# A change to a kernel

A Trainium2 kernel in raw Bass. Each change is traced through the code before it is run; then its result is given, and at the end why.

## The inputs

From the reference program:

~~~python
D_MODEL = 1024
BATCH = 1
SEQ = 2048
DEPTH = 1
HEAD_DIM = 64
CONV_HEADS = 6
CONV_DIM = CONV_HEADS * HEAD_DIM
FOURIER_HEADS = 4
FOURIER_DIM = FOURIER_HEADS * HEAD_DIM
POOL_WINDOWS = (2, 4, 8, 16)
POOL_GROUPS = len(POOL_WINDOWS)
POOL_GROUP_DIM = 96
POOL_DIM = POOL_GROUPS * POOL_GROUP_DIM
MIX_DIM = CONV_DIM + FOURIER_DIM + POOL_DIM
IN_PROJ_DIM = 3 * CONV_DIM + FOURIER_DIM + POOL_DIM
CONV_WIDTH = 3
D_FF = ((8 * D_MODEL // 3 + 255) // 256) * 256
EPS = 1e-6
kernel_name = "hybrid_conv_fourier_pool_encoder"
_drawn_inputs = setup_inputs
def setup_inputs(seed: int = 0) -> dict:
    key = jax.random.key(seed)
    ks = jax.random.split(key, 16)
    f32 = jnp.float32
    nrm = lambda k, shape, fan: jax.random.normal(k, shape, f32) * (fan ** -0.5)
    return {
        "x": jax.random.normal(ks[0], (BATCH, SEQ, D_MODEL), f32),
        "g_mix": 1.0 + 0.02 * jax.random.normal(ks[1], (DEPTH, D_MODEL), f32),
        "w_in": nrm(ks[2], (DEPTH, D_MODEL, IN_PROJ_DIM), D_MODEL),
        "w_conv": nrm(ks[3], (DEPTH, CONV_WIDTH, CONV_DIM), CONV_WIDTH),
        "w_fourier": nrm(ks[4], (DEPTH, FOURIER_HEADS, HEAD_DIM, HEAD_DIM), HEAD_DIM),
        "w_pool": nrm(ks[5], (DEPTH, POOL_GROUPS, POOL_GROUP_DIM, POOL_GROUP_DIM), POOL_GROUP_DIM),
        "pool_scale": 1.0 + 0.02 * jax.random.normal(ks[6], (DEPTH, POOL_DIM), f32),
        "w_out": nrm(ks[7], (DEPTH, MIX_DIM, D_MODEL), MIX_DIM),
        "g_ffn": 1.0 + 0.02 * jax.random.normal(ks[8], (DEPTH, D_MODEL), f32),
        "w1": nrm(ks[9], (DEPTH, D_MODEL, D_FF), D_MODEL),
        "w3": nrm(ks[10], (DEPTH, D_MODEL, D_FF), D_MODEL),
        "w2": nrm(ks[11], (DEPTH, D_FF, D_MODEL), D_FF),
        "g_final": 1.0 + 0.02 * jax.random.normal(ks[12], (D_MODEL,), f32),
    }
def setup_inputs(seed=0):
    import zlib
    import numpy as np
    out = dict(_drawn_inputs(seed))
    spreads = {}
    factors = {'g_mix': 2.682, 'pool_scale': 19.852, 'g_ffn': 20.891, 'g_final': 24.031}
    for name, (base, spread) in spreads.items():
        noise = np.random.default_rng([zlib.crc32(name.encode()), seed]).standard_normal(out[name].shape)
        drawn = base * np.exp(spread * noise) if base else spread * noise
        out[name] = __import__('jax').numpy.asarray(drawn.astype(out[name].dtype))
    for name, factor in factors.items():
        out[name] = (out[name] * factor).astype(out[name].dtype)
    return out
~~~

## The kernel

This version passes the check below. Parts that the changes do not touch are left out, as marked.

~~~python
import concourse.bass as bass
from concourse import mybir
from contextlib import ExitStack
P = 128
S = 2048
D = 1024
KT = D // P
NB = S // 512
CT = 3
FT = 2
CONV = CT * P
FOUR = FT * P
# ... lines 13 to 16 left out
R1 = 16
EPS = 1e-6
PAD = 8
# ... lines 20 to 31 left out
    def sem(self, name):
        return self.stack.enter_context(self.nc.semaphore(name))
    def block(self):
        return self.stack.enter_context(self.nc.Block())
def mm3(nc, out, terms):
    last = len(terms) - 1
    for n, ((a_hi, a_lo), (b_hi, b_lo)) in enumerate(terms):
# ... lines 39 to 42 left out
def split_lo(nc, out, whole, hi):
    return nc.vector.tensor_tensor(out, whole, hi.bitcast(F32), ALU.subtract)
# ... lines 45 to 61 left out
AT_POOL = AT_X + 20 * K
# ... lines 63 to 71 left out
AT_W13 = AT_XFA + 32 * K
def stage_ab(nc, t, m, block, ident, ps, uf):
    BT = 4
    NT = 14
    LASTB = NB - 1
    TILES_Z = NT * NB
    HALO = 2 * PAD
    PW = HALO + 512 + PAD
    OW = 512 + PAD
    STEPS = 3
    F_TILES = range(2, 8)
# ... lines 83 to 91 stand in the diff
    wconv, invw, invcnt, edge, ss, rstd, consts, pscale = place(
        nc, AT_SMALL + 512, ("wconv", [P, CT, 3]), ("invw", [P, CT]), ("invcnt", [P, CT, 2 * PAD]),
        ("edge", [P, 2 * PAD]), ("ss", [P, 2]), ("rstd", [P, 2]), ("consts", [P, 2]),
        ("pscale", [P, CT]))
    xT = [place(nc, at, *pair(f"xT{s}", [P, KT, 512])) for s, at in enumerate((AT_R0, AT_R1))]
    w_hi, w_lo, w_raw = place(nc, AT_W, *pair("w", [P, 3, KT, P]), ("w_raw", [P, 3, KT, P]))
    x_in, xn, g_b = place(nc, AT_X, ("x_in", [P, 2, D]), ("xn", [P, 2, D]), ("g_b", [P, D]))
    pb, sums, pooled = place(nc, AT_POOL, ("pb", [P, CT, PW]), ("sums", [P, 2, PW]), ("pooled", [P, CT, OW]))
    pr_hi, pr_lo = place(nc, AT_PR, *pair("pr", [P, CT, OW]))
    X, ub, bb = place(nc, AT_CONV, ("X", [P, 514]), ("ub", [P, CT, 516]), ("bb", [P, CT, 514]))
    wp_hi, wp_lo = place(nc, AT_WP, *pair("wp", [P, CT, CT * P]))
    (yp,) = place(nc, AT_YP, ("yp", [P, CT, OW]))
    wp_raw, dft, wf = place(nc, AT_G3, ("wp_raw", [P, CT, CT * P]), ("dft", [P, 2, P]), ("wf", [P, FT, P]))
    m_hi, m_lo, us_hi, us_lo, tw_raw, tw_hi, tw_lo, ab_hi, ab_lo, g = place(
        nc, AT_R0, *pair("m", [P, FT, 3 * P]), *pair("us", [P, 2, FT, P]), ("tw_raw", [P, 2, 2, P]),
        *pair("tw", [P, 2, 2, P]), *pair("ab", [P, 2, FT, 3 * P]), ("g", [P, 2, 2, FT, P]))
    (g3,) = place(nc, AT_X, ("g3", [P, MB, FT, P]))
    g3_hi, g3_lo, t16, t16_hi, t16_lo = place(
        nc, AT_G3, *pair("g3s", [P, 2, CH, P]), ("t16", [P, 64]), *pair("t16", [P, 64]))
    wo = [place(nc, at, *pair(f"wo{e}", [P, KT, 512])) for e, at in enumerate((AT_R0, AT_R1))]
    c_ld, x_c_ld = m.sem("a_c_ld"), m.sem("a_x_c_ld")
    t16_ld = m.sem("a_t16_ld")
    x_ld = [m.sem(f"a_x_ld{i}") for i in range(2)]
# ... lines 115 to 121 stand in the diff
        m.sem(f"a_{n}") for n in ("consts", "sq", "ms", "rstd", "xn", "tr", "xhi", "xlo"))
    whi_done, wlo_done = m.sem("a_whi"), m.sem("a_wlo")
    z_mm = m.sem("a_z_mm")
    act_ev, dve_ev = m.sem("a_act_ev"), m.sem("a_dve_ev")
    tap0, tap1, tap2, conv_done, carried = (m.sem(f"a_{n}") for n in ("tap0", "tap1", "tap2", "conv", "carried"))
    pstep, pool_done = m.sem("a_pstep"), m.sem("a_pool")
    wph, wpl, prh, prl, p_mm, p_ev = (m.sem(f"a_{n}") for n in ("wph", "wpl", "prh", "prl", "p_mm", "p_ev"))
    mix_mm, mhi, mlo = m.sem("f_mix_mm"), m.sem("f_mhi"), m.sem("f_mlo")
    ush, usl, twh, twl = (m.sem(f"f_{n}") for n in ("ush", "usl", "twh", "twl"))
    f1_mm, abh, abl, f2_mm, g_ev = (m.sem(f"f_{n}") for n in ("f1_mm", "abh", "abl", "f2_mm", "g_ev"))
    t16h, t16l, g3h, g3l, f3_mm, f3_ev = (m.sem(f"f_{n}") for n in ("t16h", "t16l", "g3h", "g3l", "f3_mm", "f3_ev"))
    def h_tile(G):
        return G % NT >= 5 and (G % NT - 5) % 3 == 1
# ... lines 135 to 138 left out
    def w_dest(G):
        if G < TILES_Z:
            return w_hi[:, G % 3, :, :], w_lo[:, G % 3, :, :]
        e, j = divmod(G - TILES_Z, 4)
        return tuple(x[:, 2 * j:2 * j + 2, :] for x in wo[e])
    def w_src(G):
        raw = w_raw[:, G % 3, :, :]
        return raw if G < TILES_Z else raw.rearrange("p a b -> p (a b)").rearrange("p (k d) -> p k d", k=2)
    def w_free(engine, G):
        if G < TILES_Z:
            if G >= 3:
                engine.wait_ge(z_mm, G - 2)
        elif G == TILES_Z:
            engine.wait_ge(f2_mm, R1)
            engine.wait_ge(g_ev, R1)
            for s in range(2):
                engine.wait_ge(g_st[s], 16 * R1 // 2)
        elif G == TILES_Z + 4:
            engine.wait_ge(z_mm, TILES_Z)
    def next_tile(b, k):
        return BT * (b + 1) + (k - 2) // 3 if b < LASTB and k in (2, 5, 8, 11) else None
    def steps_of(b, k):
        return [STEPS * (k - F_TILES[0]) + j for j in range(STEPS)] if b == LASTB and k in F_TILES else []
    def chunks_of(b, k):
        return F3_TILES.get(k, ()) if b == LASTB else ()
    pieces = [(j, r // P, r % P, r - 96 * j, n) for j in range(4)
              for r, n in ([(0, 96)], [(96, 32), (128, 64)], [(192, 64), (256, 32)], [(288, 96)])[j]]
    NC = 5 + 2 * FT + len(pieces)
    @block.sync
    def _(sp):
        def x_load(n):
            if n >= 2:
                sp.wait_ge(xn_done, n - 1)
            sp.dma_start(x_in[:, n % 2, :], x_v[n, :, :]).then_inc(x_ld[n % 2], 16)
        def w_load(G):
            if G >= 3:
                sp.wait_ge(wlo_done, G - 2)
            if G < TILES_Z:
                k = G % NT
                col = 3 * CONV + k * P
                if k >= 5:
                    q, r = divmod(k - 5, 3)
                    col = (CONV, 2 * CONV, 0)[r] + q * P
                src = w_v[:, :, col:col + P]
            else:
                e, j = divmod(G - TILES_Z, 4)
                rows = (slice(0, 2), slice(2, 6, 3), slice(6, 8), slice(3, 5))[j]
# ... lines 186 to 198 stand in the diff
        sp.wait_ge(zeroed, 1)
        for h in range(2 * FT):
            lane = slice(64 * (h % 2), 64 * (h % 2) + 64)
            sp.dma_start(wf[lane, h // 2, lane], t["w_fourier"][0, h, :, :]).then_inc(c_ld, 16)
        for j, tile, p0, r0, n in pieces:
            sp.dma_start(wp_raw[p0:p0 + n, tile, 96 * j:96 * j + 96], t["w_pool"][0, j, r0:r0 + n, :]
                         ).then_inc(c_ld, 16)
        x_load(4)
        def tw_load(n):
            if n >= 2:
                sp.wait_ge(twl, n - 1)
            sp.dma_start(tw_raw[:, n % 2, :, :], t["tw"][:, n, :, :]).then_inc(tw_ld[n % 2], 16)
        for G in range(TILES_Z):
            b, k = divmod(G, NT)
            w_load(G + 3)
            if b < LASTB and k in (0, 3, 6, 9):
                n = BT * (b + 1) + k // 3 + 1
                if n < TILES:
                    x_load(n)
            if b == LASTB and k == 1:
                sp.wait_ge(z_mm, NT * LASTB)
                tw_load(0)
                tw_load(1)
            for s in steps_of(b, k):
                if s + 2 < R1:
                    tw_load(s + 2)
                if s >= 2:
                    n = s - 2
                    sp.wait_ge(g_ev, n + 1)
                    sp.dma_start(t["g"][:, n, :], g[:, n % 2, :, :, :].rearrange("p i c x -> p (i c x)")
                                 ).then_inc(g_st[n % 2], 16)
            if b == LASTB and k == 8:
# ... lines 231 to 243 stand in the diff
                t0 = 512 * b - PAD
                sp.dma_start(t["yd"][:, CT:2 * CT, t0 + c0:t0 + c1], yp[:, :, c0:c1]).then_inc(py_st, 16)
            if k >= 5 and (k - 5) % 3 == 2:
                q = (k - 5) // 3
                sp.wait_ge(conv_done, CT * b + q + 1)
                c0, c1 = (1 if b == 0 else 0), (513 if b == LASTB else 512)
                t0 = 512 * b - 1
                sp.dma_start(t["yd"][:, q, t0 + c0:t0 + c1], X[:, c0:c1]).then_inc(cy_st, 16)
        for G in range(TILES_Z + 3, TILES_Z + 8):
            w_load(G)
    @block.gpsimd
    def _(pool):
        nc.gpsimd.memset(consts[:, 0:1], -0.5)
        nc.gpsimd.memset(consts[:, 1:2], EPS).then_inc(consts_set, 1)
        pool.wait_ge(consts_set, 1)
        for n in range(TILES):
            s = slice(n % 2, n % 2 + 1)
            pool.wait_ge(sq_done, n + 1)
            nc.gpsimd.tensor_tensor(ss[:, s], ss[:, s], consts[:, 1:2], ALU.add).then_inc(ms_done, 1)
            pool.wait_ge(ms_done, n + 1)
            if n >= 2:
                pool.wait_ge(xn_done, n - 1)
            nc.gpsimd.tensor_tensor(rstd[:, s], ss[:, s], consts[:, 0:1], ALU.pow).then_inc(rstd_done, 1)
    @block.scalar
    def _(act):
        def square(n):
            act.wait_ge(x_ld[n % 2], 16 * (n // 2 + 1))
            if n >= 2:
                act.wait_ge(tr_done, n - 1)
                act.wait_ge(rstd_done, n - 1)
            nc.scalar.activation(xn[:, n % 2, :], x_in[:, n % 2, :], ACT.Square, scale=D ** -0.5,
                                 accum_out=ss[:, n % 2:n % 2 + 1]).then_inc(sq_done, 1)
        def x_hi(n):
            b, j = divmod(n, BT)
            act.wait_ge(tr_done, n + 1)
            if j == 0 and b >= 2:
                act.wait_ge(z_mm, NT * (b - 1))
# ... lines 281 to 284 left out
        def w_split(G):
            act.wait_ge(w_ld[G % 3], 16 * (G // 3 + 1))
            w_free(act, G)
            nc.scalar.activation(w_dest(G)[0], w_src(G), ACT.Copy).then_inc(whi_done, 1)
# ... lines 289 to 291 left out
        uf_v = uf[:, :, :].rearrange("p c (n r) -> p r c n", r=R1)
# ... lines 293 to 296 left out
        def step(s):
            if s < R1:
# ... lines 299 to 301 left out
                for c in range(FT):
                    ins = nc.scalar.activation(ab_hi[:, s % 2, c, :], ps[:, 2 * (s % 2) + c, 0:3 * P],
                                               ACT.Copy)
                ins.then_inc(abh, 1)
                if s + 2 < R1:
                    us(s + 2)
                act.wait_ge(tw_ld[s % 2], 16 * (s // 2 + 1))
                nc.scalar.activation(tw_hi[:, s % 2, :, :], tw_raw[:, s % 2, :, :], ACT.Copy).then_inc(twh, 1)
            if s >= 2:
                n = s - 2
                act.wait_ge(f2_mm, n + 1)
                if n >= 2:
                    act.wait_ge(g_st[n % 2], 16 * (n // 2))
# ... lines 315 to 331 stand in the diff
                                 ).then_inc(f3_ev, 1)
        square(0)
        square(1)
        w_split(0)
        act.wait_ge(x_c_ld, 32)
        for n in range(BT):
            x_hi(n)
            if n + 2 < BT:
                square(n + 2)
            if n == 0:
                w_split(1)
        act.wait_ge(c_ld, 16 * NC)
        nc.scalar.activation(wp_hi[:, :, :], wp_raw[:, :, :], ACT.Copy).then_inc(wph, 1)
# ... lines 345 to 350 stand in the diff
                act.wait_ge(mix_mm, 1)
                for c in range(FT):
                    nc.scalar.activation(m_hi[:, c, P:3 * P], ps[:, c, 0:2 * P], ACT.Copy)
                    ins = nc.scalar.activation(m_hi[:, c, 0:P], ps[:, c, P:2 * P], ACT.Copy, scale=-1.0)
                ins.then_inc(mhi, 1)
# ... lines 356 to 363 stand in the diff
                    act.wait_ge(act_ev, evacuated(G)[1])
                    us(0)
                    us(1)
            elif k < 5:
                i = k - 2
                act.wait_ge(init, 1)
                if b:
                    act.wait_ge(pool_done, CT * (b - 1) + i + 1)
                evac(G, pb[:, i, HALO:HALO + 512])
            else:
                q, r = divmod(k - 5, 3)
                n = CT * b + q
                W = 513 if b == LASTB else 512
                if r == 0:
                    if n:
                        act.wait_ge(cy_st, 16 * n)
                    evac(G, X[:, 0:512])
                elif r == 2:
                    act.wait_ge(dve_ev, n + 1)
                    nc.scalar.activation(X[:, 0:W], ub[:, q, 0:W], ACT.Copy, scale=wconv[:, q, 0:1]
                                         ).then_inc(tap0, 1)
# ... lines 385 to 391 stand in the diff
                w = OW if b == LASTB else 512
                nc.scalar.activation(pr_hi[:, :, 0:w], pooled[:, :, 0:w], ACT.Copy).then_inc(prh, 1)
            if k in (8, 9):
                if k == 8 and b:
                    act.wait_ge(py_st, 16 * b)
                for o in ((0, 1), (2,))[k - 8]:
                    act.wait_ge(p_mm, CT * b + o + 1)
                    nc.scalar.activation(yp[:, o, 0:512], ps[:, 2 + o % 2, :], ACT.Copy,
                                         scale=pscale[:, o:o + 1]).then_inc(p_ev, 1)
                if b == LASTB and k == 9:
                    act.wait_ge(p_mm, CT * NB + 1)
                    for o in range(CT):
# ... lines 404 to 415 stand in the diff
        uf_v = uf[:, :, :].rearrange("p c (n r) -> p r c n", r=R1)
        def norm(n):
            dve.wait_ge(rstd_done, n + 1)
            nc.vector.scalar_tensor_tensor(out=xn[:, n % 2, :], in0=x_in[:, n % 2, :],
                                           scalar=rstd[:, n % 2:n % 2 + 1], in1=g_b[:, :], op0=ALU.mult,
                                           op1=ALU.mult).then_inc(xn_done, 1)
        def x_lo(n):
            b, j = divmod(n, BT)
            dve.wait_ge(xhi_done, n + 1)
            for i in range(2):
                sel = (slice(None), slice(4 * i, 4 * i + 4), slice(j * P, (j + 1) * P))
                ins = split_lo(nc, xT[b % 2][1][sel], ps[:, i, :].rearrange("p (k t) -> p k t", k=4),
                               xT[b % 2][0][sel])
            ins.then_inc(xlo_done, 1)
        def w_split(G):
            dve.wait_ge(whi_done, G + 1)
            split_lo(nc, w_dest(G)[1], w_src(G), w_dest(G)[0]).then_inc(wlo_done, 1)
        steps = [0]
        def chain(ins):
# ... lines 435 to 441 stand in the diff
                lo, hi = margin, E - margin
                for p0, p1 in parts:
                    chain(nc.vector.tensor_tensor(dst[p0:p1, lo:hi], src[p0:p1, lo - by:hi - by],
                                                  src[p0:p1, lo + by:hi + by], ALU.add))
            whole = [(0, P)]
# ... lines 447 to 462 stand in the diff
                    scalar=invw[p0:p1, i:i + 1], in1=U[p0:p1, PAD:E - PAD], op0=ALU.mult,
                    op1=ALU.subtract))
                if b in (0, LASTB):
                    e, c0 = (0, HALO) if b == 0 else (1, HALO + 512 - PAD)
                    ed = edge[p0:p1, e * PAD:(e + 1) * PAD]
                    chain(nc.vector.tensor_tensor(ed, w[p0:p1, c0:c0 + PAD],
                                                  invcnt[p0:p1, i, e * PAD:(e + 1) * PAD], ALU.mult))
                    chain(nc.vector.tensor_tensor(pooled[p0:p1, i, c0 - PAD:c0], ed, U[p0:p1, c0:c0 + PAD],
                                                  ALU.subtract))
            nc.vector.tensor_copy(U[:, 0:HALO], U[:, 512:512 + HALO]).then_inc(pool_done, 1)
        def step(s):
            if s < R1:
                dve.wait_ge(abh, s + 1)
                for c in range(FT):
                    ins = split_lo(nc, ab_lo[:, s % 2, c, :], ps[:, 2 * (s % 2) + c, 0:3 * P],
                                   ab_hi[:, s % 2, c, :])
                ins.then_inc(abl, 1)
                if s + 2 < R1:
                    us(s + 2)
                dve.wait_ge(twh, s + 1)
                split_lo(nc, tw_lo[:, s % 2, :, :], tw_raw[:, s % 2, :, :], tw_hi[:, s % 2, :, :]
                         ).then_inc(twl, 1)
        def us(n):
# ... lines 486 to 492 stand in the diff
            dve.wait_ge(g3h, c + 1)
            split_lo(nc, g3_lo[:, c % 2, :, :], g3[:, j * CH:(j + 1) * CH, ct, :], g3_hi[:, c % 2, :, :]
                     ).then_inc(g3l, 1)
        nc.vector.memset(wf[:, :, :], 0.0)
        nc.vector.memset(wp_raw[:, :, :], 0.0).then_inc(zeroed, 1)
        nc.vector.memset(pb[:, :, :], 0.0)
        nc.vector.memset(ub[:, :, :], 0.0)
        nc.vector.memset(bb[:, :, :], 0.0).then_inc(init, 1)
        dve.wait_ge(x_c_ld, 32)
        norm(0)
        norm(1)
        for n in range(BT):
            x_lo(n)
            if n + 2 < BT:
                norm(n + 2)
            if n < 2:
                w_split(n)
        dve.wait_ge(wph, 1)
        split_lo(nc, wp_lo[:, :, :], wp_raw[:, :, :], wp_hi[:, :, :]).then_inc(wpl, 1)
        dve.wait_ge(init, 1)
# ... lines 513 to 520 stand in the diff
                dve.wait_ge(mhi, 1)
                for c in range(FT):
                    split_lo(nc, m_lo[:, c, P:3 * P], ps[:, c, 0:2 * P], m_hi[:, c, P:3 * P])
                    ins = nc.vector.scalar_tensor_tensor(out=m_lo[:, c, 0:P], in0=ps[:, c, P:2 * P],
# ... lines 525 to 534 stand in the diff
            if 2 <= k < 5:
# ... lines 536 to 542 stand in the diff
                W = 513 if b == LASTB else 512
                if r == 1:
                    dve.wait_ge(act_ev, evacuated(G - 1)[1])
                    dve.wait_ge(z_mm, G + 1)
                    if b:
                        dve.wait_ge(carried, n - CT + 1)
                    nc.vector.tensor_tensor(ub[:, q, 2:514], ps[:, 4 + G % 3, :], X[:, 0:512], ALU.mult
                                            ).then_inc(dve_ev, 1)
                elif r == 2:
                    dve.wait_ge(tap0, n + 1)
                    dve.wait_ge(dve_ev, n + 1)
                    nc.vector.scalar_tensor_tensor(out=X[:, 0:W], in0=ub[:, q, 1:1 + W],
                                                   scalar=wconv[:, q, 1:2], in1=X[:, 0:W],
                                                   op0=ALU.mult, op1=ALU.add).then_inc(tap1, 1)
                    dve.wait_ge(tap1, n + 1)
                    nc.vector.scalar_tensor_tensor(out=X[:, 0:W], in0=ub[:, q, 2:2 + W],
                                                   scalar=wconv[:, q, 2:3], in1=X[:, 0:W],
                                                   op0=ALU.mult, op1=ALU.add).then_inc(tap2, 1)
                    dve.wait_ge(tap2, n + 1)
                    dve.wait_ge(act_ev, evacuated(G)[1])
                    nc.vector.tensor_tensor(X[:, 0:W], X[:, 0:W], bb[:, q, 0:W], ALU.mult
                                            ).then_inc(conv_done, 1)
                    if b < LASTB:
# ... lines 566 to 578 stand in the diff
        def transposes(n):
            pe.wait_ge(xn_done, n + 1)
            if n:
                pe.wait_ge(xlo_done, n)
            for k in range(KT):
                ins = nc.tensor.transpose(ps[:, k // 4, (k % 4) * P:(k % 4 + 1) * P],
                                          xn[:, n % 2, k * P:(k + 1) * P], ident[:, :])
            ins.then_inc(tr_done, 1)
        def product(G, c0, c1):
            if c0 == 0:
                pe.wait_ge(wlo_done, G + 1)
                if G >= 3:
                    pe.wait_ge(*evacuated(G - 3))
            xb = xT[G // NT % 2]
            for c in range(c0, c1):
                a, x = (w_hi[:, G % 3, c, :], w_lo[:, G % 3, c, :]), (xb[0][:, c, :], xb[1][:, c, :])
                out = ps[:, 4 + G % 3, :]
                nc.tensor.matmul(out, a[0], x[0], start=(c == 0), stop=False)
                nc.tensor.matmul(out, a[0], x[1], start=False, stop=False)
                ins = nc.tensor.matmul(out, a[1], x[0], start=False, stop=(c == KT - 1))
            if c1 == KT:
# ... lines 600 to 605 stand in the diff
                ins = mm3(nc, ps[:, 2 * (n % 2) + c, 0:3 * P],
                          [((us_hi[:, n % 2, c, :], us_lo[:, n % 2, c, :]), (m_hi[:, c, :], m_lo[:, c, :]))])
            ins.then_inc(f1_mm, 1)
        def f2(n):
            pe.wait_ge(abl, n + 1)
            pe.wait_ge(twl, n + 1)
            if n:
                pe.wait_ge(g_ev, n)
            s = n % 2
            terms = [((tw_hi[:, s, f, :], tw_lo[:, s, f, :]),
                      (ab_hi[:, s, :, P - f * P:3 * P - f * P], ab_lo[:, s, :, P - f * P:3 * P - f * P]))
                     for f in range(2)]
            mm3(nc, ps[:, 7, :].rearrange("p (c x) -> p c x", c=FT), terms).then_inc(f2_mm, 1)
        def f3(c):
            pe.wait_ge(g3l, c + 1)
            if c >= 4:
                pe.wait_ge(f3_ev, c - 3)
            for b in range(CH):
                ins = mm3(nc, ps[:, c % 4, b * 64:(b + 1) * 64],
                          [((g3_hi[:, c % 2, b, :], g3_lo[:, c % 2, b, :]), (t16_hi[:, :], t16_lo[:, :]))])
            ins.then_inc(f3_mm, 1)
# ... lines 627 to 631 left out
        for n in range(BT):
            transposes(n)
        for G in range(TILES_Z):
            b, k = divmod(G, NT)
            if (n := next_tile(b, k)) is not None:
                transposes(n)
            if k == 0:
                pe.wait_ge(xlo_done, BT * (b + 1))
            if b == LASTB and k == 0:
                pe.wait_ge(c_ld, 16 * NC)
                for c in range(FT):
                    for f in range(2):
# ... lines 644 to 652 stand in the diff
                for o in ((0, 1), (2,))[k - 8]:
                    if CT * b + o >= 2:
                        pe.wait_ge(p_ev, CT * b + o - 1 if o == 2 else CT * b)
                    if b == LASTB:
                        pe.wait_ge(abl, R1)
                    pool_mix(b, o, ps[:, 2 + o % 2, :], 0, 512).then_inc(p_mm, 1)
                if b == LASTB and k == 9:
                    pe.wait_ge(g_ev, R1)
# ... lines 661 to 684 stand in the diff
                n_act_ev=sum(not h_tile(x) for x in range(TILES_Z)),
                n_dve_ev=sum(h_tile(x) for x in range(TILES_Z)))
def stage_cd(nc, t, m, block, ident, ps, uf, ab):
    x_v = t["x"].rearrange("o (n p) d -> (o n) p d", p=P)
    xm_v = t["xmid"]
    w13_v = [t[w].rearrange("o (k p) f -> p (o k) f", p=P) for w in ("w1", "w3")]
    w2_v = t["w2"].rearrange("o (j p) d -> p (o j) d", p=P)
    HT = TILES // 2
    FW = GF * P
    XC = KT // 2
    UB = GF
# ... lines 696 to 699 left out
    (w13_raw,) = place(nc, AT_W13, ("w13_raw", [P, 2, KT, FW]))
    wo = ab["wo"]
    ys_hi, ys_lo, x_in, xm, xn, xt, g_b = place(
        nc, AT_YS, *pair("ys", [P, 2, KT, P]), ("cx_in", [P, 2, D]), ("xm", [P, 2, D]), ("cxn", [P, 2, D]),
        ("xt", [P, 2, KT, P]), ("cg_b", [P, D]))
    (ysraw,) = place(nc, AT_YSRAW, ("ysraw", [P, 2, 2 * CT, P]))
    xf = [place(nc, at, *pair(f"xf{b}", [P, KT, 512])) for b, at in enumerate((AT_XFA, AT_R1))]
    w13_hi, w13_lo = place(nc, AT_R0, *pair("w13", [P, GF, 2, KT, P]))
# ... lines 708 to 757 left out
    def _(sp):
# ... lines 759 to 762 left out
        def x_load(n, s):
            if later(n):
                sp.wait_ge(xm_done, 2 * n - 2)
            sp.dma_start(x_in[:, s, :], x_v[bass.ds(n, 1), :, :].rearrange("o p d -> p (o d)")
                         ).then_inc(x_ld[s], 16)
# ... lines 768 to 800 left out
        x_load(0, 0)
        x_load(1, 1)
# ... lines 803 to 806 left out
        with sp.Fori(0, TILES // 2 - 1) as i:
            for s in range(2):
                yr_load(2 * i + 2 + s, s)
                store(2 * i + s, s)
                x_load(2 * i + 2 + s, s)
# ... lines 812 to 875 left out
    def _(act):
        act.wait_ge(ab["z_mm"], ab["n_z"])
        act.wait_ge(ab["f3_ev"], ab["n_f3"])
        def ys(n, s, i):
# ... lines 880 to 882 left out
            nc.scalar.activation(ys_hi[:, s, 0:2 * CT, :], ysraw[:, s, :, :], ACT.Copy)
            nc.scalar.activation(ys_hi[:, s, 2 * CT:KT, :], uf[:, :, bass.ds(n * P, P)], ACT.Copy
                                 ).then_inc(ys_h, 1)
        def square(n, s):
            act.wait_ge(xm_done, 2 * n + 2)
            if later(n):
                act.wait_ge(tr_done, n - 1)
            nc.scalar.activation(xn[:, s, :], xm[:, s, :], ACT.Square, scale=D ** -0.5,
                                 accum_out=ss[:, s:s + 1]).then_inc(sq_done, 1)
# ... lines 892 to 909 left out
        for s in range(2):
            ys(2 + s, s, 1)
            square(s, s)
            evac(s, s)
        with act.Fori(1, TILES // 2 - 1) as i:
            for s in range(2):
                ys(2 * i + 2 + s, s, i + 1)
                square(2 * i + s, s)
# ... lines 918 to 920 left out
        for s in range(2):
            square(TILES - 2 + s, s)
# ... lines 923 to 995 left out
    def _(dve):
        def ys(n, s):
            dve.wait_ge(ys_h, n + 1)
            split_lo(nc, ys_lo[:, s, 0:2 * CT, :], ysraw[:, s, :, :], ys_hi[:, s, 0:2 * CT, :])
            split_lo(nc, ys_lo[:, s, 2 * CT:KT, :], uf[:, :, bass.ds(n * P, P)], ys_hi[:, s, 2 * CT:KT, :]
# ... lines 1001 to 1011 left out
        def norm(n, s):
            dve.wait_ge(rstd_done, n + 1)
            nc.vector.scalar_tensor_tensor(out=xn[:, s, :], in0=xm[:, s, :],
                                           scalar=rstd[:, s:s + 1], in1=g_b[:, :], op0=ALU.mult,
                                           op1=ALU.mult).then_inc(xn_done, 1)
# ... lines 1017 to 1024 left out
        for s in range(2):
            residual(s, s)
            ys(2 + s, s)
            norm(s, s)
        with dve.Fori(1, TILES // 2 - 1) as i:
            for s in range(2):
                residual(2 * i + s, s, i)
                ys(2 * i + 2 + s, s)
                norm(2 * i + s, s)
        for k in range(XC):
            xf_split(0, 0, k)
        for s in range(2):
            residual(TILES - 2 + s, s, HT - 1)
            if s == 0:
                norm(TILES - 2, 0)
# ... lines 1040 to 1076 left out
        norm(TILES - 1, 1)
# ... lines 1078 to 1127 left out
    def _(pe):
        def products(n, s):
            pe.wait_ge(ys_l, n + 1)
            for b in range(2):
# ... lines 1132 to 1135 left out
                mm3(nc, ps[:, 2 * s + b, :],
                    [((ys_hi[:, s, k, :], ys_lo[:, s, k, :]),
                      (wo[b][0][:, k, :], wo[b][1][:, k, :]))
                     for k in range(KT)]).then_inc(o_mm, 1)
        def transposes(n, s):
# ... lines 1141 to 1143 left out
            for k in range(KT):
# ... lines 1145 to 1161 left out
        def up(g, b):
            for f in range(GF):
                n = 2 * UB * g + UB * b + f
                for w in range(2):
# ... lines 1166 to 1169 left out
                    elif n == 0 and w == 0:
# ... lines 1171 to 1173 left out
                    ins = mm3(nc, ps[:, 2 * f + w, :],
                              [((w13_hi[:, f, w, k, :], w13_lo[:, f, w, k, :]),
                                (xf[b][0][:, k, :], xf[b][1][:, k, :])) for k in range(KT)])
# ... lines 1177 to 1179 left out
        def down(g, b):
# ... lines 1181 to 1183 left out
            for j in range(DB):
# ... lines 1185 to 1187 left out
                elif n == 0:
                    pe.wait_ge(xt_done, TILES)
                tok = slice((j // 2) * P, (j // 2 + 1) * P)
                col = slice((j % 2) * 512, (j % 2 + 1) * 512)
# ... lines 1192 to 1210 left out
def encoder_layer(nc, t):
    with Alloc(nc) as m:
        (ident,) = place(nc, AT_SMALL, ("ident", [P, P]))
        (uf,) = place(nc, AT_UF, ("uf", [P, FT, S]))
# ... lines 1215 to 1218 left out
def shape_constants():
# ... lines 1220 to 1223 left out
    norm = 1.0 / np.sqrt(S * hd)
    dft64 = np.zeros((P, 2, P))
    for f, mat in enumerate((np.cos(ang), np.sin(ang))):
        for h in range(2):
            dft64[hd * h:hd * h + hd, f, hd * h:hd * h + hd] = mat * norm
    n2 = np.arange(P)[:, None, None]
    n1 = np.arange(R1)[None, :, None]
    k2 = np.arange(P)[None, None, :]
    ang = 2 * np.pi * (((n1 + R1 * n2) * k2) % S) / S
    tw = np.stack([np.cos(ang), np.sin(ang)], axis=2)
    t16 = np.zeros((4, R1, 2, R1, 4))
    k1 = np.arange(R1)
    ang = 2 * np.pi * (np.outer(k1, k1) % R1) / R1
# ... lines 1237 to 1240 left out
    tok = np.concatenate([np.arange(PAD), np.arange(S - PAD, S)])
    cnt = (np.minimum(tok + windows[:, None] // 2, S) - np.maximum(tok - windows[:, None] // 2, 0))
    f = np.float32
    return {
        "ident": np.eye(P, dtype=f), "dft64": dft64.astype(f), "tw": tw.astype(f),
        "t16": t16.reshape(P, 64).astype(f),
        "invw": np.ascontiguousarray((1.0 / windows).reshape(CT, P).T).astype(f),
        "invcnt": np.ascontiguousarray((1.0 / cnt).reshape(CT, P, 2 * PAD).transpose(1, 0, 2)).astype(f),
    }
_INS = ["x", "g_mix", "w_in", "w_fourier", "w_pool", "w_out", "g_ffn", "w1", "w3", "w2"]
def kernel(**inputs):
# ... lines 1252 to 1257 left out
    arrays["wconv"] = np.ascontiguousarray(np.asarray(inputs["w_conv"]).reshape(3, CT, P).transpose(2, 1, 0))
    arrays["pscale"] = np.ascontiguousarray(np.asarray(inputs["pool_scale"]).reshape(CT, P).T)
# ... lines 1260 to 1263 left out
    for n, shape in (("yd", (P, 2 * CT, S)), ("g", (P, R1, 4 * P)),
                     ("xmid", (TILES, P, D)), ("xt", (P, KT, S))):
# ... lines 1266 to 1269 left out
~~~

## The check

Each version is built for the chip and then run in the instruction-level simulator with its race detector on. The run must end, and the outputs must be finite and agree with the reference within bounds. A version can fail by a data race, a semaphore race, a deadlock, NaN or inf, wrong values, a read of memory that it has not written, or a refusal by the build. The simulator fills memory that was never written with NaN and refuses most reads of bytes that still belong to an earlier tile.

## Change 1, to the kernel above

~~~diff
--- before.py
+++ after.py
@@ -83,9 +83,9 @@
     CH = 4
     MB = P // 4
     NCH = FT * MB // CH
-    F3_TILES = {11: range(0, 5), 12: range(5, 10), 13: range(10, 15)}
-    CUTS_F = (0, 1, 3, 4, 5, 7, 8)
-    CUTS_3 = (0, 2, 3, 5, 6, 8)
+    F3_TILES = {10: range(0, 4), 11: range(4, 8), 12: range(8, 12), 13: range(12, 16)}
+    CUTS_F = (0, 2, 3, 4, 5, 7, 8)
+    CUTS_3 = (0, 2, 4, 6, 8)
     x_v = t["x"].rearrange("o (n p) d -> (o n) p d", p=P)
     w_v = t["w_in"].rearrange("o (k p) c -> p (o k) c", p=P)
     wo_v = t["w_out"].rearrange("o (k p) d -> p (o k) d", p=P)
@@ -115,7 +115,7 @@
     w_ld = [m.sem(f"a_w_ld{i}") for i in range(3)]
     tw_ld = [m.sem(f"a_tw_ld{i}") for i in range(2)]
     g_st = [m.sem(f"a_g_st{i}") for i in range(2)]
-    g3_ld = m.sem("a_g3_ld")
+    g3_ld = [m.sem(f"a_g3_ld{i}") for i in range(4)]
     cy_st, py_st = m.sem("a_cy_st"), m.sem("a_py_st")
     zeroed, init = m.sem("a_zeroed"), m.sem("a_init")
     consts_set, sq_done, ms_done, rstd_done, xn_done, tr_done, xhi_done, xlo_done = (
@@ -186,13 +186,14 @@
                 src = wo_v[:, rows, e * 512:(e + 1) * 512]
             sp.dma_start(w_src(G), src).then_inc(w_ld[G % 3], 16)
         x_load(0)
-        x_load(1)
         sp.dma_start(g_b[:, :], t["g_mix"].to_broadcast([P, D])).then_inc(x_c_ld, 16)
         sp.dma_start(ident[:, :], t["ident"]).then_inc(x_c_ld, 16)
-        for G in range(3):
-            w_load(G)
+        x_load(1)
+        w_load(0)
         x_load(2)
         x_load(3)
+        w_load(1)
+        w_load(2)
         for dst, src in ((wconv[:, :, :], "wconv"), (invw[:, :], "invw"), (invcnt[:, :, :], "invcnt"),
                          (pscale[:, :], "pscale"), (dft[:, :, :], "dft64")):
             sp.dma_start(dst, t[src]).then_inc(c_ld, 16)
@@ -231,13 +232,16 @@
                 for s in range(2):
                     sp.wait_ge(g_st[s], 16 * R1 // 2)
                 sp.wait_ge(prl, NB)
-                for a in range(4):
-                    sp.dma_start(g3[32 * a:32 * a + 32, :, :, :].rearrange("p b c x -> p b (c x)"),
-                                 t["g"][32 * a:32 * a + 32, :, :].rearrange("b n (i x) -> (n i) b x", i=2)
-                                 ).then_inc(g3_ld, 16)
                 sp.wait_ge(wpl, 1)
                 sp.wait_ge(mix_mm, 1)
                 sp.dma_start(t16[:, :], t["t16"]).then_inc(t16_ld, 16)
+                for i in range(4):
+                    for a in range(4):
+                        b0 = i * MB // 4
+                        k2 = slice(32 * a + b0, 32 * a + b0 + MB // 4)
+                        sp.dma_start(g3[32 * a:32 * a + 32, b0:b0 + MB // 4, :, :].rearrange("p b c x -> p b (c x)"),
+                                     t["g"][k2, :, :].rearrange("b n (i x) -> (n i) b x", i=2)
+                                     ).then_inc(g3_ld[i], 16)
             if k == 9:
                 sp.wait_ge(p_ev, CT * (b + 1) + (b == LASTB))
                 c0, c1 = (PAD if b == 0 else 0), (OW if b == LASTB else 512)
@@ -315,17 +319,17 @@
                 nc.scalar.activation(g[:, n % 2, :, :, :], ps[:, 7, :].rearrange(
                     "p (c i x) -> p i c x", c=FT, i=2), ACT.Copy).then_inc(g_ev, 1)
         def f3_split(c):
-            act.wait_ge(g3_ld, 64)
             if c == 0:
                 act.wait_ge(t16_ld, 16)
                 nc.scalar.activation(t16_hi[:, :], t16[:, :], ACT.Copy).then_inc(t16h, 1)
             if c >= 2:
                 act.wait_ge(f3_mm, c - 1)
-            ct, j = divmod(c, NCH // FT)
+            j, ct = divmod(c, FT)
+            act.wait_ge(g3_ld[j * CH // (MB // 4)], 64)
             nc.scalar.activation(g3_hi[:, c % 2, :, :], g3[:, j * CH:(j + 1) * CH, ct, :], ACT.Copy
                                  ).then_inc(g3h, 1)
         def f3_evac(c):
-            ct, j = divmod(c, NCH // FT)
+            j, ct = divmod(c, FT)
             act.wait_ge(f3_mm, c + 1)
             out = uf[:, ct, :].rearrange("p (m b) -> p b m", b=MB)[:, j * CH:(j + 1) * CH, :]
             nc.scalar.activation(out, ps[:, c % 4, 0:64 * CH].rearrange("p (b m) -> p b m", b=CH), ACT.Copy
@@ -345,6 +349,9 @@
         for G in range(TILES_Z):
             b, k = divmod(G, NT)
             w_split(G + 2)
+            if k == NT - 1 and b == LASTB:
+                w_split(TILES_Z + 2)
+                w_split(TILES_Z + 3)
             if (n := next_tile(b, k)) is not None:
                 x_hi(n)
             if b == LASTB and k == 0:
@@ -356,8 +363,9 @@
             for s in steps_of(b, k):
                 step(s)
             for c in chunks_of(b, k):
+                if c + 2 < NCH:
+                    f3_split(c + 2)
                 f3_evac(c)
-                f3_split(c + 1)
             if k < 2:
                 evac(G, uf[:, k, b * 512:(b + 1) * 512])
                 if b == LASTB and k == 1:
@@ -385,7 +393,7 @@
                     if b:
                         act.wait_ge(carried, n - CT + 1)
                     evac(G, bb[:, q, 1:513])
-            if k == 5:
+            if k == 5 + (b == LASTB):
                 act.wait_ge(pool_done, CT * (b + 1))
                 if b:
                     act.wait_ge(p_mm, CT * b)
@@ -404,12 +412,12 @@
                         ins = nc.scalar.activation(yp[:, o, 512:OW], ps[:, 7, o * PAD:(o + 1) * PAD], ACT.Copy,
                                                    scale=pscale[:, o:o + 1])
                     ins.then_inc(p_ev, 1)
-            if b < LASTB and k in (0, 3, 6, 9):
-                square(BT * (b + 1) + k // 3)
-            if b == LASTB and k == 10:
+            if b < LASTB and k in (0, 2, 5, 8):
+                square(BT * (b + 1) + (k + 1) // 3)
+            if b == LASTB and k == 9:
                 f3_split(0)
-        f3_evac(NCH - 1)
-        for G in range(TILES_Z + 2, TILES_Z + 8):
+                f3_split(1)
+        for G in range(TILES_Z + 4, TILES_Z + 8):
             w_split(G)
     @block.vector
     def _(dve):
@@ -435,7 +443,7 @@
             steps[0] += 1
             ins.then_inc(pstep, 1)
             dve.wait_ge(pstep, steps[0])
-        def pooling(i, b):
+        def window_sums(i, b):
             E = PW if b == LASTB else PW - PAD
             U, A, B = pb[:, i, :], sums[:, 0, :], sums[:, 1, :]
             def double(dst, src, by, margin, parts):
@@ -447,16 +455,17 @@
             chain(nc.vector.tensor_tensor(A[:, 1:E], U[:, 0:E - 1], U[:, 1:E], ALU.add))
             if i == 0:
                 double(B, A, 1, 2, [(96, P)])
-                parts = [(0, 96, A), (96, P, B)]
-            elif i == 1:
-                double(B, A, 1, 2, whole)
+                return [(0, 96, A), (96, P, B)]
+            double(B, A, 1, 2, whole)
+            if i == 1:
                 double(A, B, 2, 4, [(64, P)])
-                parts = [(0, 64, B), (64, P, A)]
-            else:
-                double(B, A, 1, 2, whole)
-                double(A, B, 2, 4, whole)
-                double(B, A, 4, 8, [(32, 64), (64, P)])
-                parts = [(0, 32, A), (32, 64, B), (64, P, B)]
+                return [(0, 64, B), (64, P, A)]
+            double(A, B, 2, 4, whole)
+            double(B, A, 4, 8, [(32, 64), (64, P)])
+            return [(0, 32, A), (32, 64, B), (64, P, B)]
+        def window_means(i, b, parts):
+            E = PW if b == LASTB else PW - PAD
+            U = pb[:, i, :]
             for p0, p1, w in parts:
                 chain(nc.vector.scalar_tensor_tensor(
                     out=pooled[p0:p1, i, 0:E - 2 * PAD], in0=w[p0:p1, PAD:E - PAD],
@@ -486,7 +495,7 @@
             dve.wait_ge(ush, n + 1)
             split_lo(nc, us_lo[:, n % 2, :, :], uf_v[:, n, :, :], us_hi[:, n % 2, :, :]).then_inc(usl, 1)
         def f3_split(c):
-            ct, j = divmod(c, NCH // FT)
+            j, ct = divmod(c, FT)
             if c == 0:
                 dve.wait_ge(t16h, 1)
                 split_lo(nc, t16_lo[:, :], t16[:, :], t16_hi[:, :]).then_inc(t16l, 1)
@@ -513,8 +522,11 @@
         for G in range(TILES_Z):
             b, k = divmod(G, NT)
             w_split(G + 2)
-            if b < LASTB and k in (1, 4, 7, 10):
-                norm(BT * (b + 1) + (k - 1) // 3)
+            if k == NT - 1 and b == LASTB:
+                w_split(TILES_Z + 2)
+                w_split(TILES_Z + 3)
+            if b < LASTB and k in (1, 3, 6, 9):
+                norm(BT * (b + 1) + k // 3)
             if (n := next_tile(b, k)) is not None:
                 x_lo(n)
             if b == LASTB and k == 0:
@@ -525,10 +537,15 @@
                                                          scalar=-1.0, in1=m_hi[:, c, 0:P].bitcast(F32),
                                                          op0=ALU.mult, op1=ALU.subtract)
                 ins.then_inc(mlo, 1)
-            for s in steps_of(b, k):
+            for j, s in enumerate(steps_of(b, k)):
                 step(s)
+                if k in (3, 4, 5) and j == 0:
+                    parts = window_sums(k - 3, b)
+                elif k in (3, 4, 5) and j == 1:
+                    window_means(k - 3, b, parts)
             for c in chunks_of(b, k):
-                f3_split(c + 1)
+                if c + 2 < NCH:
+                    f3_split(c + 2)
             if b == LASTB and k == 1:
                 us(0)
                 us(1)
@@ -536,7 +553,8 @@
                 if k == 2 and b:
                     dve.wait_ge(prl, b)
                 dve.wait_ge(act_ev, evacuated(G)[1])
-                pooling(k - 2, b)
+                if b < LASTB:
+                    window_means(k - 2, b, window_sums(k - 2, b))
             elif k >= 5:
                 q, r = divmod(k - 5, 3)
                 n = CT * b + q
@@ -566,13 +584,14 @@
                         dve.wait_ge(conv_done, n + 1)
                         nc.vector.tensor_copy(ub[:, q, 0:2], ub[:, q, 512:514])
                         nc.vector.tensor_copy(bb[:, q, 0:1], bb[:, q, 512:513]).then_inc(carried, 1)
-            if k == 6:
+            if k == 6 + (b == LASTB):
                 dve.wait_ge(prh, b + 1)
                 w = OW if b == LASTB else 512
                 split_lo(nc, pr_lo[:, :, 0:w], pooled[:, :, 0:w], pr_hi[:, :, 0:w]).then_inc(prl, 1)
-            if b == LASTB and k == 10:
+            if b == LASTB and k == 9:
                 f3_split(0)
-        for G in range(TILES_Z + 2, TILES_Z + 8):
+                f3_split(1)
+        for G in range(TILES_Z + 4, TILES_Z + 8):
             w_split(G)
     @block.tensor
     def _(pe):
@@ -600,6 +619,9 @@
                 ins.then_inc(z_mm, 1)
         def f1(n):
             pe.wait_ge(usl, n + 1)
+            if n == 0:
+                pe.wait_ge(mlo, 1)
+                pe.wait_ge(p_ev, CT * LASTB)
             if n >= 2:
                 pe.wait_ge(abl, n - 1)
             for c in range(FT):
@@ -644,9 +666,23 @@
                         ins = nc.tensor.matmul(ps[:, c, f * P:(f + 1) * P], dft[:, f, :], wf[:, c, :],
                                                start=True, stop=True)
                 ins.then_inc(mix_mm, 1)
-            if b == LASTB and k == F_TILES[0]:
-                pe.wait_ge(mlo, 1)
-                pe.wait_ge(p_ev, CT * LASTB)
+            if steps_of(b, k):
+                for j, s in enumerate(steps_of(b, k)):
+                    product(G, CUTS_F[2 * j], CUTS_F[2 * j + 1])
+                    if s < R1:
+                        f1(s)
+                    if s >= 2:
+                        f2(s - 2)
+                    product(G, CUTS_F[2 * j + 1], CUTS_F[2 * j + 2])
+            elif chunks_of(b, k):
+                for j, c in enumerate(chunks_of(b, k)):
+                    product(G, CUTS_3[j], CUTS_3[j + 1])
+                    if c == 0:
+                        pe.wait_ge(t16l, 1)
+                        pe.wait_ge(p_ev, CT * NB + 1)
+                    f3(c)
+            else:
+                product(G, 0, KT)
             if k in (8, 9):
                 pe.wait_ge(prl, b + 1)
                 pe.wait_ge(wpl, 1)
@@ -661,24 +697,6 @@
                     for o in range(CT):
                         ins = pool_mix(b, o, ps[:, 7, o * PAD:(o + 1) * PAD], 512, OW)
                     ins.then_inc(p_mm, 1)
-            if steps_of(b, k):
-                for j, s in enumerate(steps_of(b, k)):
-                    if s < R1:
-                        f1(s)
-                    product(G, CUTS_F[2 * j], CUTS_F[2 * j + 1])
-                    if s >= 2:
-                        f2(s - 2)
-                    product(G, CUTS_F[2 * j + 1], CUTS_F[2 * j + 2])
-            elif chunks_of(b, k):
-                if k == 11:
-                    pe.wait_ge(t16l, 1)
-                    pe.wait_ge(p_ev, CT * NB + 1)
-                for j, c in enumerate(chunks_of(b, k)):
-                    f3(c)
-                    product(G, CUTS_3[j], CUTS_3[j + 1])
-            else:
-                product(G, 0, KT)
-        f3(NCH - 1)
     return dict(wo=wo, wlo=wlo_done, z_mm=z_mm, p_mm=p_mm, g3l=g3l, f3_mm=f3_mm, f3_ev=f3_ev, cy_st=cy_st,
                 py_st=py_st, act_ev=act_ev, dve_ev=dve_ev, n_wlo=(TILES_Z + 4, TILES_Z + 8), n_z=TILES_Z,
                 n_p=CT * NB + 1, n_f3=NCH, n_cy=16 * CT * NB, n_py=16 * NB,
~~~

### Trace

**Step 1. The hunks, in order.**
- F3_TILES covers tiles 10 to 13 with 4 chunks each; CUTS_F and CUTS_3 change.
- `g3_ld` becomes four semaphores.
- Sync start: `x_load(1)`, `w_load(1)` and `w_load(2)` are issued later.
- Sync k==8: t16 is loaded first, then g3 in 4 slices of b by 4 partition groups.
- ACT and DVE `f3_split`, and `f3_evac`: `j, ct = divmod(c, FT)`.
- ACT loop: `w_split(58)` and `w_split(59)` at the head of tile 55; f3 splits run two ahead; prh moves to k=6 in the last block; squares move to k=0,2,5,8; the tail starts at 60.
- DVE: `pooling` is cut into `window_sums` and `window_means`; norms move to k=1,3,6,9; prl moves to k=7; same two early splits.
- PE: f1(0) takes the mlo and p_ev waits; products go ahead of f1, f3 and pool_mix; the final `f3(NCH-1)` is gone.

**Step 2. Chunk counts.** MB=32, CH=4, so NCH = 2*32/4 = 16. The new ranges are 0-3, 4-7, 8-11, 12-15, which is 16 chunks, so no trailing f3 or f3_evac is owed. CUTS_3 (0,2,4,6,8) gives four product pieces ending at KT=8. CUTS_F has 7 entries for 3 steps, read as 0..2..3, 3..4..5, 5..7..8, all covered.

**Step 3. g3 slices.** Slice i loads b0=8i..8i+7 for each a and increments `g3_ld[i]` four times, to 64. Chunk c has j=c//2 and reads b 4j..4j+3; its index is 4j//8 = j//2. For j=0, 1 that is 0; for j=7 it is 3. Each wait is for the full 64, so partial DMA counts cannot meet it. DRAM rows 32a+b0.. match the old mapping. g3 takes 32 KiB from AT_X and reaches over pb, sums and part of pooled. `sp.wait_ge(prl, NB)` still stands in front of the loads, and prl's fourth increment follows prh and every pooling op on DVE. Closed.

**Step 4. t16 and g3_hi over wp_raw, dft, wf.** Sync waits wpl and mix_mm before the t16 load. ACT's `f3_split(0)` waits `t16_ld` first, so it inherits both. Closed.

**Step 5. g3_hi and g3_lo slots.** Split 2 on ACT waits f3_mm>=1, so f3(0) has released slot 0; split 15 waits 14. DVE waits `g3h, c+1`, which follows that ACT wait. In tile 10 PE runs product(52,0,2), then f3(0), which needs g3l 1, supplied in tile 9. ACT's `f3_split(2)` then passes and f3(2) finds g3l 3. At c=14 and 15 no split follows. No cycle here.

**Step 6. PSUM banks.** Products use banks 4-6, f1 uses 0-3, f2 uses 7, pool_mix uses 2 and 3, its tail 7, f3 0-3. f1(0) waits mlo and p_ev>=9. pool_mix in the last block waits abl 16; its tail waits g_ev 16; f3(0) waits p_ev 13; f3(4) waits f3_ev 1. All engine pairs on one bank are ordered.

**Step 7. Pooling split.** In the last block sums(i) run at k=3+i, first step, and means at the second. pb[:, 0] is evacuated at k=2 and DVE waited for it there; pb[:, 2] at k=4, used at k=5. `step` touches neither sums nor pooled, and each op in `chain` waits pstep. `parts` is set at j=0 before its use at j=1. pool_done reaches 12 at DVE k=5; ACT wants it at k=6; prh 4 then feeds prl at k=7. Holds.

**Step 8. Norm and square moves.** With base=4(b+1): square(base+1) at k=2 needs x_load(base+1), sync k=0; square(base+2) at k=5 needs transposes(base), PE k=2, and the load of sync k=3, which needs norm(base), DVE k=1; square(base+3) at k=8 needs norm(base+1) at k=3. Indices (k+1)//3 and k//3 give 0,1,2,3. Nothing blocks.

**Step 9. Sync start.** ACT's first `w_split(0)` needs `w_load(0)`, issued before `x_load(2)`. `w_load(1)` follows `x_load(3)`, which waits xn_done 2; norm(0) and norm(1) need squares 0 and 1 and x_c_ld 32 only. Passes.

**Step 10. Early weight splits: is piece 59 loaded by then?** ACT at G=55 (b=3, k=13) does `w_split(57)`, then `w_split(58)`, `w_split(59)`, before anything else in that tile. `w_split(59)` waits `w_ld[59 % 3]` = `w_ld[2]` >= 16*(59//3+1) = 320. Loads on that semaphore up to load 59 are G=2,5,...,56,59: twenty of them, and without load 59 it stands at 304.

Sync's loop issues `w_load(G + 3)`, so its last trip, G=55, issues load 58. Load 59 is the first of `for G in range(TILES_Z + 3, TILES_Z + 8)`, after the loop body. `w_split(58)` is thus served: 58 is issued at the head of that trip and needs only wlo_done 56.

**Step 11. What stands in front of load 59?** In sync's trip G=55, k=13 meets `(k - 5) % 3 == 2`, q=2, so `sp.wait_ge(conv_done, CT * b + q + 1)` asks for 12. The 12th conv_done comes from DVE in tile 55, r==2, after `dve.wait_ge(tap0, n + 1)` with n=11, that is tap0 12. The 12th tap0 is ACT's `X[:, 0:W]` activation in tile 55, r==2, which stands after `w_split(59)` in ACT's program.

The circle: ACT waits for load 59; load 59 is behind sync's wait for conv_done 12; conv_done 12 needs tap0 12; tap0 12 is behind ACT's wait. DVE is held too: its own `w_split(59)` waits whi_done 60 before the conv code of tile 55.

**Step 12. Can anything else supply it?** `w_ld[2]` is incremented only by `w_load` in the printed lines, and conv_done only at r==2, once per q: 4 blocks times 3 = 12, so 11 before this tile. Formerly splits 58 and on came after the loop, where tap0 12 had already been issued. The circle does not depend on timing.

**Step 13. Weighing.** Steps 2 to 9 show no race or wrong index ahead of this point. The certain failure is the wait cycle in tile 55 among ACT, DVE and sync, met on every schedule. The forecast is a deadlock.

Verdict before the run: it deadlocks (chance of passing: 3 in 100).

### Result

The version deadlocked.

~~~text
DeadlockException: Deadlock detected!
simulate(): machine quiescent with 11 timeline(s) still parked — deadlock:
  Core 0: ACT waits for SP, SP waits for DVE, DVE waits for ACT.
  The program has branches, so an instruction said to be still to come may never run.
  Core 0: ACT is stuck at I-1148 (Activation, kernel.py:292): a_w_ld2 (Sem107) is 304 and must be >= 320. SP I-333 (DMACopy, kernel.py:187) would add 16, but comes 1 instruction after I-331, where SP is stuck; 1 more instruction would add to it.
  Core 0: SP is stuck at I-331 (DMACopy, kernel.py:255): a_conv (Sem136) is 11 and must be >= 12. DVE I-1933 (TensorTensor, kernel.py:581) would add 1, but comes 7 instructions after I-1921, where DVE is stuck.
  Core 0: DVE is stuck at I-1921 (TensorTensor, kernel.py:44): a_whi (Sem128) is 59 and must be >= 60. ACT I-1148 (Activation, kernel.py:292) would add 1, but ACT is stuck at it; 4 more instructions would add to it.
  Core 0: PE is stuck at I-4161 (EventSemaphore, just before kernel.py:39): f_g3l (Sem161) is 14 and
~~~

## Trying a fix

Steps 10 and 11 found this fault. ACT's `a_w_ld2` at 304, short of 320, is load 59 missing; SP's `a_conv` at 11, short of 12, holds that load back; DVE's `a_whi` at 59, short of 60, closes the circle. The printed PE line is cut.

~~~diff
--- before.py
+++ after.py
@@ -213,4 +213,6 @@
             b, k = divmod(G, NT)
             w_load(G + 3)
+            if G == TILES_Z - 1:
+                w_load(TILES_Z + 3)
             if b < LASTB and k in (0, 3, 6, 9):
                 n = BT * (b + 1) + k // 3 + 1
@@ -254,5 +256,5 @@
                 t0 = 512 * b - 1
                 sp.dma_start(t["yd"][:, q, t0 + c0:t0 + c1], X[:, c0:c1]).then_inc(cy_st, 16)
-        for G in range(TILES_Z + 3, TILES_Z + 8):
+        for G in range(TILES_Z + 4, TILES_Z + 8):
             w_load(G)
     @block.gpsimd
~~~

Load 59 now precedes sync's wait for conv_done 12. It needs wlo_done 57, which DVE supplies in tile 54, so ACT and DVE can finish split 59 and reach the conv code. Loads 60 to 63 keep their order, and each is issued once. The remaining risk is the second stage: wlo_done 60 now comes before the last conv work, and left-out waits might rely on the former order. A pass is likely. Chance of passing: 85 in 100.

The patched version passed the check.

The run confirms that issuing load 59 ahead of sync's wait for `conv_done` cures the deadlock; the patched version was not run on a chip. No hunk of the change is given up. Sync's last X store now also stands behind load 59's wait for `wlo_done` 57. The forecast's worry about second-stage waits was a guess at left-out lines, and the check reported no fault there. The other hunks passed only together, so none is proven alone.

## Why change 1 failed

Each engine's program is in order, so a load can serve a split only if no wait in front of it on sync depends on work behind that split. This comes from the code. Before the change, split 59 stood after the loop, behind the conv work that sync waits for. On a chip the same waits could not be met either; the Trainium skill's page on debugging hangs lists an unsatisfiable set of semaphore waits as a usual cause of a hang (not run).

The trace in hindsight. The forecast of a deadlock was right, and by the right cause. Step 10 decided it and step 11 closed the circle; both hold against the message. The patched version keeps every hunk of the change, so its pass agrees with steps 2 to 9 on the f3 order, the g3 slices, the banks, the pooling split and the moved norms and squares, without proving any of them alone.

To carry over. When a consumer's step is moved earlier in its engine's program, find the place where the producer's queue issues the matching load, and check that no wait ahead of that load depends on work now placed behind the consumer.
